# A change to a kernel

A Trainium2 kernel in raw Bass. Each change is traced through the code before it is run; then its result is given, and at the end why.

## The inputs

From the reference program:

~~~python
D_MODEL = 1024
BATCH = 1
SEQ = 2048
DEPTH = 2
DEC_BATCH = 8
DEC_SEQ = 8
PAST_LEN = 8192
PAGE_SIZE = 128
N_EVEN = (DEPTH + 1) // 2
N_ODD = DEPTH // 2
HEAD_DIM = 64
H_FOX = 8
H_RET = 8
FOX_W = H_FOX * HEAD_DIM
RET_W = H_RET * HEAD_DIM
MIX_W = FOX_W + RET_W
EVEN_IN = 3 * FOX_W + H_FOX + 3 * RET_W + MIX_W
EVEN_SPLITS = [FOX_W, 2 * FOX_W, 3 * FOX_W, 3 * FOX_W + H_FOX, 3 * FOX_W + H_FOX + RET_W, 3 * FOX_W + H_FOX + 2 * RET_W, 3 * FOX_W + H_FOX + 3 * RET_W]
Q_BLOCK = 128
RET_CHUNK = 128
ROPE_BASE = 10000.0
LRU_W = D_MODEL
LRU_BLOCKS = 8
LRU_BW = LRU_W // LRU_BLOCKS
CONV_W = 4
LRU_C = 8.0
PLE_DIM = 256
NORM_EPS = 1e-6
NEG_INF = -1e30
kernel_name = 'fox_retention_rglru_hybrid_step'
F32 = jnp.float32
~~~

The reference program's inputs, by name, type and shape:

~~~text
x_prompt: float32 [1, 2048, 1024]
x_sample: float32 [8, 8, 1024]
cache_fox_k: float32 [1, 640, 128, 8, 64]
cache_fox_v: float32 [1, 640, 128, 8, 64]
cache_fox_logf: float32 [1, 640, 128, 8]
page_table: int32 [8, 64]
state_ret: float32 [1, 8, 8, 64, 64]
state_lru_h: float32 [1, 8, 1024]
state_lru_conv: float32 [1, 8, 3, 1024]
p_prompt: float32 [2, 1, 2048, 256]
p_sample: float32 [2, 8, 8, 256]
norm_w: float32 [2, 1024]
w_in_even: float32 [1, 1024, 4104]
b_forget: float32 [1, 8]
ret_gn_w: float32 [1, 512]
w_out_even: float32 [1, 1024, 1024]
w_in_odd: float32 [1, 1024, 2048]
conv_w: float32 [1, 4, 1024]
conv_b: float32 [1, 1024]
gate_r_w: float32 [1, 8, 128, 128]
gate_r_b: float32 [1, 1024]
gate_i_w: float32 [1, 8, 128, 128]
gate_i_b: float32 [1, 1024]
lru_lambda: float32 [1, 1024]
w_out_odd: float32 [1, 1024, 1024]
ple_proj: float32 [2, 256, 1024]
ple_norm_w: float32 [2, 1024]
ple_gate_w: float32 [2, 1024, 1024]
final_norm_w: float32 [1024]
~~~

## The kernel

This version passes the check below. Parts that the changes do not touch are left out, as marked.

~~~python
from contextlib import ExitStack
import numpy as np
import concourse.bass as bass
from concourse import mybir
F32 = mybir.dt.float32
F32R = mybir.dt.float32r
I32 = mybir.dt.int32
ACT = mybir.ActivationFunctionType
ALU = mybir.AluOpType
AX = mybir.AxisListType
P = 128
D = 1024
KC = D // P
SEQ = 2048
NB, NS = 8, 8
ROWS = NB * NS
PT = SEQ // P
T = PT + 1
LAST = T - 1
H, HD = 8, 64
W = H * HD
G = 512
EVEN_IN = 7 * W + H + W
PLE = 256
PAGE = 128
# ... lines 26 to 28 left out
SLOTS = 4
QUAD = P // SLOTS
class Count:
    def __init__(self, sem, per=1, ahead=None):
        self.sem, self.per, self.ahead = sem, per, LEAD * per if ahead is None else ahead
    def at(self, t, j=None):
        j = self.per - 1 if j is None else j
        value = t * self.per + j + (self.ahead + 1)
        assert (value if isinstance(value, int) else value.min_val) > 0, (self.sem, t, j)
        return self.sem, value
def lead(eng, *counts):
    for c in counts:
        eng.sem_inc(c.sem, c.ahead)
class Phase:
# ... lines 43 to 48 left out
    def sb(self, name, shape, dt=F32):
        return self.ctx.enter_context(self.nc.sbuf_tensor(f"{self.name}_{name}", shape, dt))
    def ps(self, name, shape, dt=F32):
        return self.ctx.enter_context(self.nc.psum_tensor(f"{self.name}_{name}", shape, dt))
    def sem(self, name):
        self.sems.append(self.nc.alloc_semaphore(f"{self.name}_{name}"))
        return self.sems[-1]
    def count(self, name, per=1, ahead=None):
        return Count(self.sem(name), per, ahead)
def each_tile(eng, step, tiles=T, unroll=2, peel=3):
    pairs = (tiles - peel) // 2
    assert pairs * 2 + peel == tiles
    with eng.Fori(0, pairs) as i:
        for par in range(2):
            step(2 * i + par, i, par)
    for t in range(2 * pairs, tiles):
        step(t, t // 2, t % 2)
# ... lines 66 to 74 left out
    def __init__(self, ph, pieces, bufs, more=()):
# ... lines 76 to 97 left out
class GatesAside:
    def __init__(self, ph, io, weights, ps_two, ps_one, start):
        self.io, self.start, self.weights = io, start, weights
# ... lines 101 to 108 left out
        self.before = ph.sb("f_before", [P, P])
# ... lines 110 to 139 left out
    def at(self, t):
        return t - self.start if isinstance(t, int) and t >= self.start else None
    def load(self, sp):
        io = self.io
# ... lines 144 to 185 left out
    def on_scalar(self, act, t):
# ... lines 187 to 197 left out
        if 0 <= r < self.R:
# ... lines 199 to 201 left out
            act.copy(self.cut[:, 0].rearrange("p h (s i) -> p h s i", s=SLOTS), self.by_slot(self.rel)).then_inc(self.high, 1)
    def on_vector(self, dve, t):
# ... lines 204 to 213 left out
        if n == 2:
# ... lines 215 to 218 left out
            dve.tensor_tensor_scan(self.before[:, :], self.consts[:, 3, :], self.total[:, :], 0.0, ALU.mult, ALU.add).then_inc(self.f_step, 1)
# ... lines 220 to 240 left out
        if r < self.R:
# ... lines 242 to 248 left out
            dve.tensor_tensor_scan(self.incl[:, :, :].rearrange("p h k -> p (h k)"), self.keep[:, :, :].rearrange("p h k -> p (h k)"),
                                   self.lf[:, :, :].rearrange("p h k -> p (h k)"), 0.0, ALU.mult, ALU.add).then_inc(self.summed, 1)
# ... lines 251 to 271 left out
class AttentionTables:
    def __init__(self, ph, io):
        self.io = io
        self.ident = ph.sb("ident", [P, P])
        self.mask = ph.sb("mask", [P, P])
        self.mask_t = ph.sb("mask_t", [P, P])
# ... lines 278 to 283 stand in the diff
        groups = NB * io["n_pages"] // SLOTS
        self.quads = ph.sb("page_quads", [P, groups], I32)
# ... lines 286 to 288 left out
        self.rows_scaled = ph.sem("rows_scaled")
        self.rows_made = ph.sem("rows_made")
# ... lines 291 to 297 stand in the diff
                         (self.own[:, :, :], self.io["own_half"]), (self.keep[:, :], self.io["batch_keep"]),
                         (self.gathered[:, :, :], self.io["sum_rows"])]:
            sp.dma_start(dst, src).then_inc(self.samp_in, 16)
# ... lines 301 to 311 left out
def in_proj(nc, io, half):
    with ExitStack() as ctx:
        ph = Phase(nc, ctx, f"in{half}")
# ... lines 315 to 342 left out
        ident = ph.sb("ident", [P, P]) if first else None
# ... lines 344 to 355 left out
        consts_in = ph.sem("consts_in")
# ... lines 357 to 382 left out
        def _(sp):
            for s in u_stored + z_stored:
                sp.sem_inc(s, 16)
            if first:
                sp.dma_start(ident[:, :], io["identity"]).then_inc(consts_in, 16)
                sp.dma_start(nw[:, :], io["norm_w"][0:1, :].broadcast_to([P, D])).then_inc(consts_in, 16)
# ... lines 389 to 406 left out
            def step(t, i, par):
                if first and not static(t + 2, LAST):
                    sp.wait_ge(*xn_made.at(t))
                    sp.wait_ge(*evac[rot].at(t))
                    fetch(t + 2, par)
                if first:
                    sp.wait_ge(*lo_cut.at(t))
                    sp.dma_start(row(io["u_hi"], t), u_hi[:, par].rearrange("p k n -> p (k n)").bitcast(F32)).then_inc(u_stored[par], 16)
                    sp.dma_start(row(io["u_lo"], t), u_lo[:, par].rearrange("p k n -> p (k n)").bitcast(F32)).then_inc(u_stored[par], 16)
                for g in range(GN):
                    sp.wait_ge(*kept(g, t))
                    sp.dma_start(row(dests[g], t), z[:, g, :]).then_inc(z_stored[g], 16)
                if not first:
                    side.store(sp, t)
                if not first and not static(t + 2, LAST):
                    fetch(t + 2, par)
# ... lines 423 to 450 left out
            def step(t, i, par):
                if first and not static(t + 1, LAST):
                    norm(t + 1, i + par, 1 - par)
                    cut(t + 1, i + par, 1 - par)
                for g in by_act:
                    act.wait_ge(*z_done.at(t, g))
                    if g in gated:
                        act.wait_ge(*silu_made.at(t - 1, g - 2))
                        act.activation(half_z[:, g - 2, :], ps_z[:, g, :], ACT.Copy, scale=0.5)
                        act.activation(tanh_z[:, g - 2, :], ps_z[:, g, :], ACT.Tanh, scale=0.5).then_inc(evac[g].sem, 1)
                    else:
                        act.wait_ge(z_stored[g], 16 * (t + 1))
                        act.activation(z[:, g, :], ps_z[:, g, :], ACT.Copy, scale=HD ** -0.5 if first and g == 0 else 1.0).then_inc(evac[g].sem, 1)
                if not first:
                    side.on_scalar(act, t)
# ... lines 466 to 477 left out
                def step(t, i, par):
                    pool.wait_ge(*silu_made.at(t, 1))
                    pool.wait_ge(z_stored[3], 16 * (t + 1))
                    pool.tensor_tensor(z[:, 3, :], silu_z[:, :], gn[:, :], ALU.mult).then_inc(gate_weighed.sem, 1)
                    side.gather(pool, t)
# ... lines 483 to 549 left out
        def _(pe):
            lead(pe, turned, z_done)
            def turn(t):
# ... lines 553 to 571 left out
            def step(t, i, par):
                if first:
                    pe.wait_ge(*lo_cut.at(t))
                else:
                    pe.wait_ge(u_in[par], 32 * (i + 1))
                group(t, par, 0)
                group(t, par, 1)
                if first and not static(t + 1, LAST):
                    turn(t + 1)
                group(t, par, 2)
                group(t, par, 3)
                if not first:
                    side.on_tensor(pe, t)
# ... lines 585 to 588 left out
def sample_retention(nc, io, ahead):
    with ExitStack() as ctx:
        ph = Phase(nc, ctx, "prep")
        ident = ph.sb("ident", [P, P])
# ... lines 593 to 604 left out
        o_t = ph.sb("o_turned", [HD, H, ROWS])
# ... lines 606 to 608 left out
        ps_o = ph.ps("ps_o", [P, G])
# ... lines 610 to 624 left out
        added = ph.sem("added")
# ... lines 626 to 648 left out
        def _(pe):
# ... lines 650 to 661 left out
            for h in range(H):
                pe.matmul(ps_o[0:HD, h * ROWS:(h + 1) * ROWS], nat[:, 2, h * HD:(h + 1) * HD], sc[:, h, :], start=True, stop=False,
                          skip_group_check=True)
                for b in range(NB):
                    at = h * ROWS + b * NS
                    last = pe.matmul(ps_o[0:HD, at:at + NS], state[:, b, h, :], q_dec[:, h, b * NS:(b + 1) * NS], start=False, stop=b == NB - 1,
                                     skip_group_check=True)
# ... lines 669 to 671 left out
                if h >= 2:
                    pe.wait_ge(added, h - 1)
# ... lines 674 to 680 left out
        def _(act):
            for n in range(2):
                act.wait_ge(qk_done, n + 1)
                act.copy(qkt[:, n].rearrange("p h r -> p (h r)"), ps_t[0:HD, n, :]).then_inc(kept, 1)
            act.wait_ge(o_done, 1)
            act.copy(o_t[:, :, :].rearrange("p h r -> p (h r)"), ps_o[0:HD, :]).then_inc(o_kept, 1)
            act.wait_ge(back, 1)
            act.copy(out[:, :, :].rearrange("p h e -> p (h e)"), ps_b[0:ROWS, :]).then_inc(out_made, 1)
        @block.vector
        def _(dve):
# ... lines 691 to 703 left out
            for h in range(H):
# ... lines 705 to 709 left out
                dve.scalar_tensor_tensor(out=new[:, h % 2], in0=state[:, :, h, :], scalar=float(io["gamma_new"][h]),
                                         in1=ps_u[0:HD, h % 2, :].rearrange("p (b e) -> p b e", b=NB), op0=ALU.mult,
                                         op1=ALU.add).then_inc(added, 1)
            ahead.make_index(dve)
def attention(nc, io, tables):
    with ExitStack() as ctx:
        ph = Phase(nc, ctx, "att")
        GQ = SEQ // G
        B4 = G // P
        steps = sum(B4 * (g + 1) for g in range(GQ))
        MROW = 96
        NP = io["n_pages"]
        PAIRS = H // 2
# ... lines 723 to 726 left out
        HB = W // QUAD
        KR = 2
        assert KG * PAGE == G and NKG % KR == 0 and 2 * NVC == NKG and NB == H
        def group_of(s):
            g = next(g for g in range(GQ) if s < B4 * (g + 1) * (g + 2) // 2)
            return g, s - B4 * g * (g + 1) // 2
# ... lines 733 to 735 left out
        def fox_events(last):
            out, u = [], 0
            for s in range(steps + 2):
                if s < steps:
                    g, kt = group_of(s)
                    pair = [("score", g, s, kt)]
                    cost = 0.46 * cut_width(kt - B4 * g)
                    dt, n = (s + AHEAD) // steps, (s + AHEAD) % steps
                    if not (dt and last):
                        ng, b, c = looks(n)
# ... lines 746 to 754 stand in the diff
                    out.append((0.0, ("exp", *group_of(s)[:1], s, group_of(s)[1])))
                    if not (dt and last) and n == B4 * (ng + 1) * (ng + 2) // 2 - 1:
                        out.append((0.0, ("make_top", dt, ng)))
                    before = (s + AHEAD - 1) // steps, (s + AHEAD - 1) % steps
                    pg = looks(before[1])[0]
                    if s and not (before[0] and last) and before[1] == B4 * (pg + 1) * (pg + 2) // 2 - 1:
# ... lines 761 to 769 left out
        def cut_width(over):
            return 1.0 - 0.25 * max(over, 0)
# ... lines 772 to 853 left out
        nat = ph.sb("fox_natural", [P, 2, PT, HD])
        q_a = ph.sb("fox_q_a", [P, 2, SEQ], F32R)
# ... lines 856 to 867 stand in the diff
        ident, mask, mask_t = tables.ident, tables.mask, tables.mask_t
        sel, sel_new, causal, own = tables.sel, tables.sel_new, tables.causal, tables.own
        keep, gathered, consts_in = tables.keep, tables.gathered, tables.consts_in
# ... lines 871 to 882 left out
        kt = ph.sb("samp_kt", [P, 2, HB, PAGE])
# ... lines 884 to 904 left out
        ps_o = ph.ps("fox_ps_o", [P, G])
        ps_x = ph.ps("fox_ps_x", [P, G])
# ... lines 907 to 916 left out
            return ap.rearrange("p (n x q) -> p x n q", n=SLOTS, q=NS)
        head_in = ph.sem("head_in")
# ... lines 919 to 925 stand in the diff
        maxed = ph.count("maxed", steps)
        topped = ph.count("topped", GQ)
        top_high = ph.count("top_high", GQ)
        top_low = ph.count("top_low", GQ)
        top_turned = ph.count("top_turned", GQ)
        scored = ph.count("scored", steps)
# ... lines 932 to 937 stand in the diff
        normed = ph.count("normed", GQ)
        turned = ph.count("turned", 2 * GQ)
        high_kept = ph.count("high_kept", 2 * GQ)
        low_kept = ph.count("low_kept", 2 * GQ)
        doubled = ph.count("doubled", 2 * GQ)
        x_read = ph.sem("odd_bank_read")
        pool_set = ph.sem("pool_rows_set")
        pool_passed = ph.sem("pool_passed")
# ... lines 946 to 959 left out
        rows_kept = ph.count("s_rows_kept")
# ... lines 961 to 981 left out
        new_weighed = ph.count("s_new_weighed")
        totalled = ph.count("s_totalled")
# ... lines 984 to 989 stand in the diff
            def one(t, i, par, listed):
                for kind, *rest in listed:
                    if kind in handlers:
                        handlers[kind](t, i, par, *rest)
            def step(t, i, par):
                one(t, i, par, events[static(t, H - 2)])
            return one, step
# ... lines 997 to 1008 left out
        def _(sp):
            sp.sem_inc(stored, 16)
# ... lines 1011 to 1013 left out
            sp.wait_ge(tables.samp_in, 6 * 16)
# ... lines 1015 to 1018 left out
            def load_bias(b, c):
                for x in range(2):
                    sp.dma_start(rel[x * 2 * H:(x + 1) * 2 * H, c % 2, :].rearrange("p (g n k) -> p g n k", g=2, n=2).bitcast(F32),
                                 io["rel"][bass.ds(b, 1), x].rearrange("o (g h) (n m) k -> (o h n) g m k", g=2, n=SLOTS)[:, :, 2 * c:2 * c + 2, :])\
                        .then_inc(rel_in[c % 2], 16)
# ... lines 1024 to 1030 stand in the diff
                             io["neg_cum"][:, bass.ds(t, 1)].rearrange("n o t p -> n (o t p)")).then_inc(cum_in[par], 16)
            for c in range(2):
                load_bias(0, c)
# ... lines 1034 to 1037 left out
            def s_weigh(t, i, par, c, y):
# ... lines 1039 to 1041 left out
                sp.sem_inc(sp_passed, 1)
# ... lines 1043 to 1055 left out
            one, step = run({"s_weigh": s_weigh, "s_score": s_score})
# ... lines 1057 to 1059 left out
            def head(t, i, par):
                step(t, i, par)
                sp.wait_ge(*normed.at(t))
                if not static(t + 2, H - 1):
                    sp.wait_ge(*turned.at(t + 1))
                    fetch(t + 2, par)
                sp.dma_start(io["fo"][0:PT, :, bass.ds(t * HD, HD)].rearrange("t p d -> p t d"), out_sb[:, :, :]).then_inc(stored, 16)
            each_tile(sp, head, H, peel=2)
            sp.wait_ge(*out_kept.at(NB - 1))
            for copy in range(2):
                for h in range(H):
                    at = h // 2 * QUAD + h % 2 * NS
                    sp.dma_start(io["fo"][LAST, copy * ROWS:(copy + 1) * ROWS, h * HD:(h + 1) * HD].rearrange("(b t) d -> t b d", b=NB),
                                 out_s[at:at + NS, :, :]).then_inc(s_stored, 16)
            sp.wait_ge(s_stored, 2 * H * 16)
# ... lines 1075 to 1081 stand in the diff
            def load_new(b, par):
                pool.wait_ge(*new_weighed.at(b - 2))
                pool.dma_start(v_new[:, par, :], io["fv"][LAST, bass.ds(b * NS, NS), :]).then_inc(v_new_in[par], 16)
            def s_turn(t, i, par, n, p):
# ... lines 1086 to 1089 left out
                if n + KR == NKG:
                    pool.wait_ge(*rows_kept.at(b + 1))
                pool.sem_inc(pool_passed, 1)
# ... lines 1093 to 1095 left out
                    gather(b + 1, par, n + KR - NKG)
            def turn(t, i, par, dt, j, u):
                t, i, par = ahead(t, i, par, dt)
                c = slice((j // 2) * G, (j // 2 + 1) * G)
                pool.wait_ge(*high_kept.at(t, j))
                pool.wait_ge(*(doubled.at(t, j - 1) if j else doubled.at(t - 1)))
                pool.sem_inc(pool_passed, 1)
                if j % 2 == 0:
                    ins = pool.tensor_copy(q_b[0:HD, par, c], q_a[0:HD, par, c].bitcast(F32))
# ... lines 1105 to 1110 stand in the diff
                    pool.wait_ge(*k_turned.at(t))
                    pool.tensor_copy(rows_now[:, par, :], tables.rows[:, bass.ds((t + 2) * NKG, NKG)]).then_inc(rows_kept.sem, 1)
            pool.wait_ge(tables.rows_made, 1)
            pool.tensor_copy(rows_now[:, 0, :], tables.rows[:, 0:NKG]).then_inc(rows_kept.sem, 1)
            pool.tensor_copy(rows_now[:, 1, :], tables.rows[:, NKG:2 * NKG]).then_inc(rows_kept.sem, 1)
            pool.wait_ge(*rows_kept.at(1))
            for n in range(KR):
                gather(0, 0, n)
# ... lines 1119 to 1125 stand in the diff
        def _(act):
            lead(act, exped, o_copied, high_kept, placed, s_kept, s_exped, flip_kept, new_exped)
            act.sem_inc(x_read, OPEN)
            act.wait_ge(s_consts_in, 3 * 16)
            act.wait_ge(tables.samp_in, 6 * 16)
            act.copy(sel_r[:, :], sel[:, :]).then_inc(sel_cut, 1)
# ... lines 1132 to 1138 left out
            def top_keep(t, i, par, dt, g, u):
                t, i, par = ahead(t, i, par, dt)
                act.wait_ge(*top_turned.at(t, g))
                act.copy(q_b[MROW:MROW + 2, par, g * G:(g + 1) * G], ps_x[0:2, :]).then_inc(x_read, 1)
            def exps(t, i, par, g, s, kt):
# ... lines 1144 to 1154 stand in the diff
                dst = q_a if j % 2 == 0 else k_a
                act.copy(dst[0:HD, par, (j // 2) * G:(j // 2 + 1) * G], ps_x[0:HD, :]).then_inc(high_kept.sem, 1)
            def s_place(t, i, par):
# ... lines 1158 to 1162 left out
                act.copy(k_cur[:, bpar, :, :], turned_qk[:, 1, :, bass.ds(b * NS, NS)]).then_inc(placed.sem, 1)
            def s_keep(t, i, par, c):
# ... lines 1165 to 1167 left out
                act.copy(sc[:, c * G:(c + 1) * G], ps_s[:, :]).then_inc(s_kept.sem, 1)
            def s_exp(t, i, par, dt, c):
# ... lines 1170 to 1175 left out
                for g in range(2):
                    half = slice(g * G // 2, (g + 1) * G // 2)
# ... lines 1178 to 1181 left out
            def s_flip(t, i, par, c):
                act.wait_ge(*flipped.at(t, c))
                act.wait_ge(*s_weighed.at(t, 2 * (c - 2) + 1))
                act.copy(by_quarter(prob_t[:, c % 2, :]), ps_t[:, :].rearrange("p (x n q) -> p x n q", n=SLOTS, q=NS)).then_inc(flip_kept.sem, 1)
            def s_exp_new(t, i, par):
# ... lines 1187 to 1192 left out
            one, step = run({"top": top_keep, "exp": exps, "keep": copy_out, "turn": turn, "s_place": s_place, "s_keep": s_keep,
                             "s_exp": s_exp, "s_flip": s_flip, "s_exp_new": s_exp_new})
            one(-1, -1, 1, opening)
            each_tile(act, step, H, peel=2)
        @block.vector
# ... lines 1198 to 1204 stand in the diff
            dve.wait_ge(s_consts_in, 3 * 16)
            for n in range(2):
                dve.tensor_copy(spread_qk[:, n], nat_s[:, n, :].rearrange("p (b d) -> p b d", b=HB).unsqueeze(2).broadcast_to([ROWS, HB, SLOTS, QUAD]))\
                    .then_inc(spread_made, 1)
            dve.wait_ge(tables.samp_in, 6 * 16)
            dve.wait_ge(set_pe, 3)
            dve.tensor_copy(lf_t[:, :], ps_v[0:H, 0:ROWS]).then_inc(setup, 1)
            dve.wait_ge(setup, 1)
            dve.tensor_tensor_scan(cum_new[:, :], keep[:, :], lf_t[:, :], 0.0, ALU.mult, ALU.add).then_inc(setup, 1)
# ... lines 1214 to 1220 stand in the diff
                dve.wait_ge(*looked.at(t, n))
                if c == g:
                    dve.tensor_tensor(ps_n[:, w - P:w], ps_n[:, w - P:w], mask[:, :], ALU.add).then_inc(look_masked.sem, 1)
                    dve.wait_ge(*look_masked.at(t, b))
                if n == B4 * g * (g + 1) // 2:
                    dve.wait_ge(*topped.at(t - 1, g))
                dve.tensor_reduce(part_max[:, g, b % B4, c:c + 1], ps_n[:, 0:w], AX.X, ALU.max).then_inc(maxed.sem, 1)
            def make_top(t, i, par, dt, g):
                t, i, par = ahead(t, i, par, dt)
                dve.wait_ge(*maxed.at(t, sum(B4 * (x + 1) for x in range(g + 1)) - 1))
# ... lines 1231 to 1238 left out
            def mask_score(t, i, par, g, s, kt):
                if kt >= B4 * g:
                    r = (kt - B4 * g) * P
                    dve.wait_ge(*scored.at(t, s))
                    dve.tensor_tensor(ps_k[:, s % 2, r:r + P], ps_k[:, s % 2, r:r + P], mask_t[:, :], ALU.add).then_inc(score_masked.sem, 1)
            def norm(t, i, par, g, u):
                x = ps_x[:, :].rearrange("p (b n) -> p b n", b=B4)
                dve.wait_ge(*o_turned.at(t, g))
# ... lines 1247 to 1250 left out
                dve.tensor_tensor(out_sb[:, g * B4:(g + 1) * B4, :], x[:, :, 0:HD],
                                  inv[:, :].unsqueeze(2).broadcast_to([P, B4, HD]), ALU.mult).then_inc(normed.sem, 1)
                dve.wait_ge(*normed.at(t, g))
                dve.sem_inc(x_read, 1)
            def turn(t, i, par, dt, j, u):
# ... lines 1256 to 1258 left out
                dst = q_a[HD:P, par, c] if j % 2 == 0 else k_b[0:HD, par, c]
                high = (q_a if j % 2 == 0 else k_a)[0:HD, par, c].bitcast(F32)
                dve.tensor_tensor(dst, ps_x[0:HD, :], high, ALU.subtract).then_inc(low_kept.sem, 1)
                dve.wait_ge(*low_kept.at(t, j))
                dve.sem_inc(x_read, 1)
            def s_turn(t, i, par, n, p):
# ... lines 1265 to 1269 left out
                ins = dve.transpose(kt[:, n % 2, :, :].rearrange("p c (s i) -> p s c i", s=SLOTS)[:, p * two:(p + 1) * two],
                                    k_ring[:, n % KR, p * two * W:(p + 1) * two * W])
                if p == 1:
                    ins.then_inc(k_turned.sem, 1)
# ... lines 1274 to 1314 left out
            def s_total(t, i, par):
# ... lines 1316 to 1318 left out
                dve.tensor_reduce(totals[:, par, :], sums[:, :, :], AX.X, ALU.add).then_inc(totalled.sem, 1)
# ... lines 1320 to 1323 left out
            def s_rows(t, i, par):
# ... lines 1325 to 1328 left out
                dve.tensor_tensor(picked[:, :], masked[:, 0, :], masked[:, 1, :], ALU.add).then_inc(closing.sem, 1)
                dve.wait_ge(*closing.at(t, 2))
                dst = out_s[:, t, :] if isinstance(t, int) else out_s[:, bass.ds(t, 1), :].rearrange("p o d -> p (o d)")
                dve.tensor_scalar(dst, picked[:, :], inv_s[:, :], None, ALU.mult).then_inc(out_kept.sem, 1)
            one, step = run({"look": look, "make_top": make_top, "score": mask_score, "out": norm, "turn": turn, "s_turn": s_turn, "s_top": s_top,
                             "s_bias_new": s_bias_new, "s_peak": s_peak, "s_negate": s_negate, "s_stat": s_stat, "s_flip_new": s_flip_new,
                             "s_total": s_total, "s_invert": s_invert, "s_rows": s_rows})
            one(-1, -1, 1, opening)
            each_tile(dve, step, H, peel=2)
        @block.tensor
# ... lines 1339 to 1345 stand in the diff
                pe.wait_ge(spread_made, n + 1)
                for b in range(HB):
                    at = b % (HB // 2) * ROWS
                    last = pe.transpose(banks[2 * b // HB][:, at:at + ROWS], spread_qk[:, n, b].rearrange("p r d -> p (r d)"), ident[0:ROWS, 0:ROWS])
                last.then_inc(set_pe, 1)
            pe.wait_ge(bd_zeroed, 1)
            pe.transpose(ps_v[0:H, 0:ROWS], io["logf"][0:ROWS, LAST, :], ident[0:ROWS, 0:ROWS]).then_inc(set_pe, 1)
# ... lines 1353 to 1357 left out
            pe.wait_ge(qk_kept, 2)
            pe.wait_ge(bd_zeroed, 1)
# ... lines 1360 to 1366 stand in the diff
                    pe.wait_ge(*doubled.at(t))
                    pe.wait_ge(*low_kept.at(t))
                    pe.wait_ge(cum_in[par], 16 * (i + 1))
                pe.wait_ge(*(maxed.at(t, n - 1) if n else maxed.at(t - 1)))
                w = G if c < g else (b % B4 + 1) * P
# ... lines 1372 to 1381 left out
            def score(t, i, par, g, s, kt):
# ... lines 1383 to 1385 left out
                pe.wait_ge(*(exped.at(t, s - 2) if s >= 2 else exped.at(t - 1, s - 2 + steps)))
# ... lines 1387 to 1394 left out
            def weigh(t, i, par, g, s, kt):
                r = max(kt - B4 * g, 0) * P
                pe.wait_ge(*exped.at(t, s))
# ... lines 1398 to 1410 stand in the diff
                    pe.wait_ge(*x_free(t, u))
                t, i, par = ahead(t, i, par, dt)
                pe.wait_ge(head_in, 32 * (t + 1))
                pe.sem_inc(pe_passed, 1)
                for b in range(B4):
# ... lines 1416 to 1431 left out
            def s_flip(t, i, par, c):
# ... lines 1433 to 1438 left out
                pe.sem_inc(pe_passed, 1)
# ... lines 1440 to 1468 left out
            def s_flip_new(t, i, par):
                pe.wait_ge(*new_exped.at(t))
                pe.wait_ge(*flip_kept.at(t, 0))
                pe.sem_inc(pe_passed, 1)
# ... lines 1473 to 1475 left out
            def s_weigh_new(t, i, par):
                pe.wait_ge(*new_kept.at(t))
                pe.wait_ge(v_new_in[par], 16 * (i + 1))
                pe.sem_inc(pe_passed, 1)
# ... lines 1480 to 1490 left out
            def s_peak_turn(t, i, par):
# ... lines 1492 to 1494 left out
                pe.sem_inc(pe_passed, 1)
                pe.transpose(ps_t[0:2, 0:P], top_s[:, bpar, :], ident[:, :]).then_inc(peak_turned.sem, 1)
# ... lines 1497 to 1502 left out
            one, step = run({"look": look, "top": turn_top, "score": score, "weigh": weigh, "out": turn_out, "turn": turn,
# ... lines 1504 to 1507 left out
def retention(nc, io, held):
    with ExitStack() as ctx:
        ph = Phase(nc, ctx, "ret")
        PAIRS = H // 2
        QB = 5
        DB = 3
        ident = ph.sb("ident", [P, P])
# ... lines 1515 to 1528 left out
        o_t = ph.sb("o_turned", [P, PAIRS, P])
# ... lines 1530 to 1540 left out
        ps_o = ph.ps("ps_o", [P, PAIRS, P])
# ... lines 1542 to 1544 left out
        consts_in = ph.sem("consts_in")
# ... lines 1546 to 1562 left out
        added = ph.count("added")
# ... lines 1564 to 1679 left out
            def step(t):
                act.wait_ge(*var_made.at(t))
                act.activation(var[:, 2, :], var[:, 1, :], ACT.Sqrt).then_inc(rooted.sem, 1)
                if prompt(t + 3):
                    place(t + 3)
                weights.make_high(act, *next_piece(t, 1))
                if prompt(t + 1):
                    keep_o(t + 1)
                act.wait_ge(*a_turned.at(t))
                act.wait_ge(a_stored[t % 2], 32 * (t // 2 + 1))
                act.copy(a_hi[:, t % 2, :], ps_a[:, :]).then_inc(a_high.sem, 1)
                if t < LAST:
                    square(t + 1)
# ... lines 1693 to 1733 left out
            def step(t):
                dve.wait_ge(*squared.at(t))
                dve.tensor_reduce(var[:, 0, :], sq[:, :, :], AX.X, ALU.add).then_inc(var_sum.sem, 1)
                dve.wait_ge(*var_sum.at(t))
                dve.tensor_scalar(var[:, 1, :], var[:, 0, :], 1.0 / HD, EPS, ALU.mult, ALU.add).then_inc(var_made.sem, 1)
                if prompt(t):
                    add_update(t)
                dve.wait_ge(*rooted.at(t))
                dve.reciprocal(var[:, 3, :], var[:, 2, :]).then_inc(inverted.sem, 1)
                dve.wait_ge(*inverted.at(t))
                dve.tensor_tensor(normed[:, :, :], centred_rows(t), var[:, 3, :].unsqueeze(2).broadcast_to([P, H, HD]), ALU.mult)\
                    .then_inc(normed_rows.sem, 1)
                dve.wait_ge(*normed_rows.at(t))
                dve.wait_ge(gate_in[t % 2], 48 * (t // 2 + 1))
                dve.wait_ge(*a_turned.at(t - 2))
                dve.tensor_tensor(gated[:, t % 2, W:], normed[:, :, :].rearrange("p h e -> p (h e)"), gate[:, t % 2, W:], ALU.mult)\
                    .then_inc(gated_rows.sem, 1)
                if t:
                    cut(t - 1)
                if prompt(t + 2):
                    decay_scores(t + 2)
                if prompt(t + 3):
                    decay_q(t + 3)
# ... lines 1757 to 1766 left out
        def _(pe):
# ... lines 1768 to 1785 left out
            def attend(t):
# ... lines 1787 to 1790 left out
                for a in range(PAIRS):
                    pe.matmul(ps_o[:, a, :], state[:, a].rearrange("p n e -> p (n e)"), q_dec[:, t % DB, a, :], start=a == 0, stop=False,
                              skip_group_check=True)
# ... lines 1794 to 1840 left out
        self.ph = ph
# ... lines 1842 to 1851 left out
def tail(nc, io, layer, held=None):
    with ExitStack() as ctx:
        ph = Phase(nc, ctx, f"tail{layer}")
# ... lines 1855 to 1864 left out
        ident = ph.sb("ident", [P, P])
# ... lines 1866 to 1889 left out
        ps_o = ph.ps("ps_o", [P, 2, G])
        ps_g = ph.ps("ps_g", [P, 2, G])
        ps_t = ph.ps("ps_t", [P, 2, G])
        consts_in = ph.sem("consts_in")
# ... lines 1894 to 1924 left out
        def half(ap, g):
# ... lines 1926 to 1953 left out
            def step(t, i, par):
                if not static(t + 2, LAST):
                    sp.wait_ge(*p_turned.at(t))
                    fetch_p(t + 2, par)
                if first:
                    sp.wait_ge(*h2_made.at(t))
                    sp.dma_start(row(io["h"], t), h[:, par, :]).then_inc(h_stored[par], 16)
                    sp.wait_ge(*u_low.at(t))
                    sp.dma_start(row(io["u_hi"], t), u_hi[:, :].bitcast(F32)).then_inc(out_stored, 16)
                    sp.dma_start(row(io["u_lo"], t), u_lo[:, :].bitcast(F32)).then_inc(out_stored, 16)
                else:
                    sp.wait_ge(*u_made.at(t))
                    sp.dma_start(row(io["y"], t), e[:, :]).then_inc(out_stored, 16)
                if not static(t + 2, LAST):
                    sp.wait_ge(*u_made.at(t))
                    if first:
                        sp.wait_ge(h_stored[par], 16 * (i + 2))
                    sp.wait_ge(*out_done.at(t))
                    fetch(t + 2, par)
# ... lines 1973 to 1997 left out
            def step(t, i, par):
                for g in range(2):
                    act.wait_ge(*gate_done.at(t, g))
                    act.activation(ps_g[:, g, :], ps_g[:, g, :], ACT.Tanh, scale=0.5).then_inc(tanhed.sem, 1)
                act.wait_ge(*h2_made.at(t))
                act.activation(e[:, :], h[:, par, :], ACT.Square, accum_out=stat[:, 4:5]).then_inc(h2_squared.sem, 1)
                act.wait_ge(*h2_mean.at(t))
                act.activation(stat[:, 6:7], stat[:, 5:6], ACT.Sqrt).then_inc(h2_root.sem, 1)
                if first:
                    for g in range(2):
                        act.wait_ge(*u_turned.at(t, g))
                        act.wait_ge(out_stored, 32 * (t + 1))
                        act.copy(half(u_hi, g), ps_t[:, g, :]).then_inc(u_high.sem, 1)
                if not static(t + 1, LAST):
                    cut_h1(t + 1, i + par, 1 - par)
                if not static(t + 2, LAST):
                    cut_p(t + 2, i + 1, par)
                if not static(t + 1, LAST):
                    square_e(t + 1, i + par, 1 - par)
# ... lines 2017 to 2101 left out
        def _(pe):
# ... lines 2103 to 2130 left out
            def turn(src, done, free):
# ... lines 2132 to 2153 left out
            def step(t, i, par):
                gate(t)
                if not static(t + 1, LAST):
                    out_proj(t + 1, i + par, 1 - par)
                if first:
                    turn(e, u_turned, [[u_made.at(t), h1_low.at(t, g), u_low.at(t - 1, g)] for g in range(2)])
                if not static(t + 1, LAST):
                    proj(t + 1, 1 - par, 0)
                    turn_h1(t + 1, 1 - par)
                if not static(t + 2, LAST):
                    turn_p(t + 2, i + 1, par)
                if not static(t + 1, LAST):
                    proj(t + 1, 1 - par, 1)
# ... lines 2167 to 2173 left out
def lru(nc, io):
    with ExitStack() as ctx:
        ph = Phase(nc, ctx, "lru")
# ... lines 2177 to 2196 left out
        ident = ph.sb("ident", [P, P])
# ... lines 2198 to 2224 left out
        ps_x = ph.ps("ps_x", [P, 2, G])
# ... lines 2226 to 2228 left out
        consts_in = ph.sem("consts_in")
# ... lines 2230 to 2239 left out
        rows_kept = ph.sem("rows_kept")
# ... lines 2241 to 2411 left out
            def step(t, i, par):
                for b in range(BH):
                    if b + 1 < BH:
                        keep(t, i, par, b + 1)
                    elif t < END:
                        if t + 1 == END:
                            keep_rows(END)
                        keep(t + 1, i + par, 1 - par, 0)
                    gate(t, i, par, b)
                    cut(t, i, par, b)
                    if t == LG:
                        later_high(b)
# ... lines 2424 to 2510 left out
            def step(t, i, par):
                for b in range(BH):
                    if b + 1 < BH:
                        convolve(t, i, par, b + 1)
                    elif t < END:
                        convolve(t + 1, i + par, 1 - par, 0)
                    recur(t, i, par, b)
                    if t == LG:
                        later_low(b)
# ... lines 2520 to 2522 left out
        def _(pe):
# ... lines 2524 to 2533 left out
            def turn_rows(t, b):
                for n, (bank, done, free) in enumerate([(ps_x, x_done, x_kept), (ps_g, g_done, silu_made)]):
                    pe.wait_ge(rows_kept, 2 * side(t) + n + 1)
                    pe.wait_ge(*before(free, t, b, 2))
                    pe.transpose(bank[:, b % 2, 0:ROWS], new_rows[:, n, b * P:(b + 1) * P], ident[0:ROWS, 0:ROWS]).then_inc(done.sem, 1)
# ... lines 2539 to 2564 left out
            def step(t, i, par):
                for b in range(BH):
                    if b + 1 < BH:
                        project(t, i, par, b + 1)
                    elif t < END:
                        project(t + 1, i + par, 1 - par, 0)
                    gate(t, i, par, b)
            pe.wait_ge(consts_in, 96)
            project(0, 0, 0, 0)
            each_group(step)
def trunk(nc, io):
    with ExitStack() as ctx:
# ... lines 2577 to 2580 left out
        with ExitStack() as over:
            tables = AttentionTables(Phase(nc, over, "att_tables"), io)
# ... lines 2583 to 2592 left out
def tables(n_pages):
# ... lines 2594 to 2600 left out
    c["identity"] = np.eye(P)
    c["centre"] = np.kron(np.eye(2), np.eye(HD) - 1.0 / HD)
    c["upper"] = np.triu(np.ones((P, P)))
    c["ones"] = np.ones((P, P))
# ... lines 2605 to 2610 stand in the diff
    slab = np.arange(P)
    head, quarter, new = slab // QUAD, slab // NS % SLOTS, slab % NS
    heads = [(np.arange(H)[:, None] == SLOTS * g + head[None]) for g in range(2)]
    c["slab_heads"] = np.stack(heads, axis=1)
    c["slab_rows"] = np.tile(np.arange(P // NS)[:, None] == (slab // NS)[None], (2, 1))
# ... lines 2616 to 2673 left out
    io = {k: nc.dram_tensor(k, list(v.shape), mybir.dt.from_np(v.dtype), kind="ExternalInput").ap() for k, v in arrays.items()}
# ... lines 2675 to 2690 left out
~~~

## The check

Each version is built for the chip and then run in the instruction-level simulator with its race detector on. The run must end, and the outputs must be finite and agree with the reference within bounds. A version can fail by a data race, a semaphore race, a deadlock, NaN or inf, wrong values, a read of memory that it has not written, or a refusal by the build. The simulator fills memory that was never written with NaN and refuses most reads of bytes that still belong to an earlier tile.

## Change 1, to the kernel above

~~~diff
--- before.py
+++ after.py
@@ -278,6 +278,7 @@
         self.sel = ph.sb("sel", [4 * H, P])
         self.sel_new = ph.sb("sel_new", [H, 2, P])
         self.causal = ph.sb("causal", [P, NS])
+        self.fold = ph.sb("fold", [P, HD + 1])
         self.own = ph.sb("own_half", [P, 2, HD])
         self.keep = ph.sb("keep", [H, ROWS])
         self.gathered = ph.sb("sum_rows", [P, 2, P])
@@ -291,7 +292,7 @@
         self.consts_in = ph.sem("consts_in")
         self.samp_in = ph.sem("samp_consts_in")
     def load(self, sp):
-        for dst, name in [(self.ident, "identity"), (self.mask, "causal_bias"), (self.mask_t, "causal_bias_t")]:
+        for dst, name in [(self.ident, "identity"), (self.mask, "causal_bias"), (self.mask_t, "causal_bias_t"), (self.fold, "fold")]:
             sp.dma_start(dst[:, :], self.io[name]).then_inc(self.consts_in, 16)
         for dst, src in [(self.sel[:, :], self.io["slab_rows"]),
                          (self.sel_new[:, :, :], self.io["slab_heads"]), (self.causal[:, :], self.io["causal_slab"]),
@@ -746,9 +747,9 @@
                         pair.append(("look", dt, ng, b, c, n))
                         cost += 0.46
                     out.append((cost, *pair))
-                if s >= 2:
+                if s % 2 and s >= 3:
                     g, kt = group_of(s - 2)
-                    out.append((0.87 * cut_width(kt - B4 * g), ("weigh", g, s - 2, kt)))
+                    out.append((0.5 * (cut_width(kt - 1 - B4 * g) + cut_width(kt - B4 * g)), ("weigh", g, s - 3, kt - 1), ("weigh", g, s - 2, kt)))
                     if kt == B4 * (g + 1) - 1:
                         out.append((0.0, ("keep", g)))
                 if s < steps:
@@ -856,12 +857,13 @@
         q_b = ph.sb("fox_q_b", [P, 2, SEQ], F32R)
         k_a = ph.sb("fox_k_a", [P, 2, SEQ], F32R)
         k_b = ph.sb("fox_k_b", [P, 2, SEQ], F32R)
-        v = ph.sb("fox_v_one", [P, 2, PT, HD + 1])
+        v = ph.sb("fox_v", [P, 2, PT, HD])
+        prob_sum = ph.sb("fox_prob_sum", [P, 2, G])
         prob = ph.sb("fox_prob", [P, 4, G])
         part_max = ph.sb("fox_part_max", [P, GQ, B4, GQ])
         top = ph.sb("fox_top", [P, B4])
         neg_top = ph.sb("fox_neg_top", [P, B4, 2], F32R)
-        o_t = ph.sb("fox_o_t", [HD + 1, G])
+        o_t = ph.sb("fox_o_t", [P, G])
         inv = ph.sb("fox_inv", [P, B4])
         out_sb = ph.sb("fox_out", [P, PT, HD])
         pages = ph.sb("samp_pages", [1, NB * NP], I32)
@@ -919,7 +921,6 @@
         v_in = [ph.sem(f"v_in{c}") for c in range(2)]
         cum_in = [ph.sem(f"cum_in{c}") for c in range(2)]
         rows_set = ph.sem("rows_set")
-        ones_set = ph.sem("ones_set")
         stored = ph.sem("stored")
         looked = ph.count("looked", steps)
         look_masked = ph.count("look_masked", PT)
@@ -932,6 +933,7 @@
         score_masked = ph.count("score_masked", PT)
         exped = ph.count("exped", steps, 4)
         weighed = ph.count("weighed", steps, 4)
+        added = ph.count("added", steps - GQ)
         o_copied = ph.count("o_copied", GQ)
         o_turned = ph.count("o_turned", GQ)
         inverted = ph.count("inverted", GQ)
@@ -984,6 +986,10 @@
         stat_moved = ph.count("s_stat_moved")
         closing = ph.count("s_closing", 3, 6)
         out_kept = ph.count("s_out_kept")
+        def added_at(t, s):
+            s = s if s >= 0 else s + steps
+            g, kt = group_of(s)
+            return added.at(t, s - (g + 1) + (kt == 0))
         def x_free(t, u):
             return x_read, t * XU + (XU + u)
         def run(handlers):
@@ -1024,7 +1030,7 @@
             def fetch(t, par, rows_ready=()):
                 for n, name in enumerate(["fq", "fk"]):
                     sp.dma_start(nat[:, n], io[name][0:PT, :, bass.ds(t * HD, HD)].rearrange("t p d -> p t d")).then_inc(head_in, 16)
-                sp.dma_start(v[:, par, :, 0:HD], io["fv"][0:PT, :, bass.ds(t * HD, HD)].rearrange("t p d -> p t d")).then_inc(v_in[par], 16)
+                sp.dma_start(v[:, par, :, :], io["fv"][0:PT, :, bass.ds(t * HD, HD)].rearrange("t p d -> p t d")).then_inc(v_in[par], 16)
                 for done in rows_ready:
                     sp.wait_ge(done, 1)
                 sp.dma_start(k_b[HD:HD + 2, par, :].bitcast(F32),
@@ -1075,7 +1081,7 @@
             sp.wait_ge(stored, 16 + 16 * H)
         @block.gpsimd
         def _(pool):
-            lead(pool, doubled, rows_kept)
+            lead(pool, doubled, rows_kept, added)
             def gather(b, par, n):
                 pool.indirect_dma_start(k_ring[:, n % KR, :], None, io["cache_k"],
                                         bass.IndirectOffsetOnAxis(ap=rows_now[:, par, n:n + 1], axis=0)).then_inc(kp_in[n % KR], 16)
@@ -1105,6 +1111,20 @@
                 else:
                     ins = pool.tensor_copy(k_a[HD:P, par, c], k_a[0:HD, par, c].bitcast(F32))
                 ins.then_inc(doubled.sem, 1)
+            def add(t, i, par, g, s, kt):
+                if kt == 0:
+                    return
+                r, out = max(kt - B4 * g, 0) * P, prob_sum[:, g % 2, :]
+                pool.wait_ge(*exped.at(t, s))
+                if kt == 1:
+                    pool.wait_ge(*(o_turned.at(t, g - 2) if g >= 2 else o_turned.at(t - 1, g - 2 + GQ)))
+                    if r:
+                        pool.tensor_copy(out[:, 0:r], prob[:, (s - 1) % 4, 0:r])
+                    ins = pool.tensor_tensor(out[:, r:G], prob[:, (s - 1) % 4, r:G], prob[:, s % 4, r:G], ALU.add)
+                else:
+                    pool.wait_ge(*added.at(t, s - (g + 1) - 1))
+                    ins = pool.tensor_tensor(out[:, r:G], out[:, r:G], prob[:, s % 4, r:G], ALU.add)
+                ins.then_inc(added.sem, 1)
             def s_exp_new(t, i, par):
                 load_new(t, par)
                 if not static(t, NB - 3):
@@ -1119,7 +1139,7 @@
             set_rows(pool, 1, pool_set)
             pool.wait_ge(s_consts_in, 3 * 16)
             pool.wait_ge(tables.samp_in, 6 * 16)
-            one, step = run({"turn": turn, "s_turn": s_turn, "s_exp_new": s_exp_new})
+            one, step = run({"turn": turn, "exp": add, "s_turn": s_turn, "s_exp_new": s_exp_new})
             one(-1, -1, 1, opening)
             each_tile(pool, step, H, peel=2)
         @block.scalar
@@ -1144,11 +1164,12 @@
                 r = max(kt - B4 * g, 0) * P
                 act.wait_ge(*(score_masked.at(t, kt) if kt >= B4 * g else scored.at(t, s)))
                 act.wait_ge(*(weighed.at(t, s - 4) if s >= 4 else weighed.at(t - 1, s - 4 + steps)))
+                act.wait_ge(*added_at(t if s >= 4 else t - 1, s - 4))
                 act.activation(prob[:, s % 4, r:G], ps_k[:, s % 2, r:G], ACT.Exp).then_inc(exped.sem, 1)
             def copy_out(t, i, par, g):
                 act.wait_ge(*weighed.at(t, sum(B4 * (x + 1) for x in range(g + 1)) - 1))
                 act.wait_ge(*(o_turned.at(t, g - 1) if g else o_turned.at(t - 1)))
-                act.copy(o_t[:, :], ps_o[0:HD + 1, :]).then_inc(o_copied.sem, 1)
+                act.copy(o_t[:, :], ps_o[:, :]).then_inc(o_copied.sem, 1)
             def turn(t, i, par, dt, j, u):
                 t, i, par = ahead(t, i, par, dt)
                 act.wait_ge(*turned.at(t, j))
@@ -1198,7 +1219,6 @@
         def _(dve):
             lead(dve, look_masked, maxed, topped, top_high, top_low, score_masked, inverted, normed, low_kept,
                  k_turned, s_maxed, new_biased, new_maxed, s_topped, most_made, neg_made, negated, new_kept, totalled, closing, out_kept)
-            dve.memset(v[:, :, :, HD:HD + 1], 1.0).then_inc(ones_set, 1)
             set_rows(dve, 0, rows_set)
             dve.memset(ps_v[:, :], 0.0)
             dve.memset(q_blk[:, :, :, :], 0.0).then_inc(bd_zeroed, 1)
@@ -1214,7 +1234,7 @@
             dve.wait_ge(set_pe, 4)
             dve.tensor_tensor(bias_new[:, :, :, :], causal[:, :].unsqueeze(1).unsqueeze(1).broadcast_to([P, 2, NB, NS]),
                               ps_v[:, 0:2 * ROWS].rearrange("p (g b s) -> p g b s", g=2, b=NB), ALU.subtract).then_inc(setup, 1)
-            dve.wait_ge(consts_in, 48)
+            dve.wait_ge(consts_in, 64)
             def look(t, i, par, dt, g, b, c, n):
                 t, i, par = ahead(t, i, par, dt)
                 w = G if c < g else (b % B4 + 1) * P
@@ -1339,7 +1359,7 @@
         def _(pe):
             lead(pe, looked, top_turned, scored, weighed, o_turned, turned,
                  s_scored, new_scored, peak_turned, back_turned, flipped, s_weighed, new_flipped, new_weighed, stat_moved)
-            pe.wait_ge(consts_in, 48)
+            pe.wait_ge(consts_in, 64)
             pe.wait_ge(s_consts_in, 3 * 16)
             pe.wait_ge(tables.samp_in, 6 * 16)
             for n, banks in enumerate([(ps_t, ps_s), (ps_n, ps_x)]):
@@ -1360,7 +1380,6 @@
             pe.wait_ge(setup, 3)
             pe.wait_ge(rows_set, 2)
             pe.wait_ge(pool_set, 2)
-            pe.wait_ge(ones_set, 1)
             def look(t, i, par, dt, g, b, c, n):
                 t, i, par = ahead(t, i, par, dt)
                 if n == 0:
@@ -1398,13 +1417,18 @@
                 if kt == 0:
                     pe.wait_ge(v_in[par], 16 * (i + 1))
                     pe.wait_ge(*(o_copied.at(t, g - 1) if g else o_copied.at(t - 1)))
-                pe.matmul(ps_o[0:HD + 1, r:G], v[:, par, kt, :], prob[:, s % 4, r:G],
-                          start=kt == 0, stop=kt == B4 * (g + 1) - 1).then_inc(weighed.sem, 1)
+                half = slice(kt % 2 * HD, kt % 2 * HD + HD)
+                pe.matmul(ps_o[half, r:G], v[:, par, kt, :], prob[:, s % 4, r:G],
+                          start=kt < 2, stop=kt >= B4 * (g + 1) - 2, skip_group_check=True).then_inc(weighed.sem, 1)
             def turn_out(t, i, par, g, u):
                 pe.wait_ge(*x_free(t, u))
                 pe.wait_ge(*o_copied.at(t, g))
                 for b in range(B4):
-                    last = pe.transpose(ps_x[:, b * P:b * P + HD + 1], o_t[:, b * P:(b + 1) * P], ident[0:HD + 1, 0:HD + 1])
+                    pe.matmul(ps_x[:, b * P:b * P + HD], o_t[:, b * P:(b + 1) * P], tables.fold[:, 0:HD], start=True, stop=True)
+                pe.wait_ge(*added.at(t, sum(B4 * (x + 1) - 1 for x in range(g + 1)) - 1))
+                for b in range(B4):
+                    last = pe.matmul(ps_x[:, b * P + HD:b * P + HD + 1], prob_sum[:, g % 2, b * P:(b + 1) * P], tables.fold[:, HD:HD + 1],
+                                     start=True, stop=True)
                 last.then_inc(o_turned.sem, 1)
             def turn(t, i, par, dt, j, u):
                 if not (isinstance(t, int) and t < 0 and j == 0):
@@ -2605,6 +2629,7 @@
     c["scan_mask"] = np.broadcast_to(np.arange(P) % PT != 0, (P, P))
     c["causal_bias"] = np.where(np.tril(np.ones((P, P))) > 0, 0, -1e30)
     c["causal_bias_t"] = c["causal_bias"].T
+    c["fold"] = np.concatenate([np.tile(np.eye(HD), (2, 1)), np.ones((P, 1))], axis=1)
     page = page_order(n_pages)
     c["later_pages"] = np.kron(np.eye(P // n_pages), page[:, None] >= page[None])
     c["head_keep"] = np.broadcast_to(np.arange(PAGE) != 0, (P, H, PAGE))
~~~

### Trace

1. Hunks in order.
 - `fold` [128, 65] is added in SBUF and loaded on `consts_in`, which now ends at 64.
 - `fox_events` emits weighs in pairs at odd s.
 - `v` loses its ones column, `prob_sum` [128, 2, 512] is new, and `o_t` grows to 128 partitions.
 - `ones_set` goes, with its memset and its wait.
 - Semaphore `added` (36 per head) and helper `added_at` are new.
 - The `fv` load fills all of `v`.
 - Pool leads `added` and gains handler `add` on "exp".
 - `exps` waits on `added_at`, and `copy_out` copies all of `ps_o`.
 - The DVE and PE constant waits become 64.
 - `weigh` writes one half of `ps_o` by the parity of kt; `turn_out` uses matmuls with `fold` and `prob_sum`.
 - `c["fold"]` is the host table.

2. Constants. `load` now issues four DMAs of 16 on `consts_in`, so 64 is the full count, and both `wait_ge(consts_in, 64)` agree. The table is two stacked 64x64 identities plus a ones column, shape [128, 65], which matches the tile. PE waits 64 before any `fold` read. `ones_set` loses its declaration, increment and only wait shown together. Closed.

3. Event pairing. GQ=4 and B4=4 give group sizes 4, 8, 12, 16, so steps=40, with starts at s=0, 4, 12, 24. All starts are even, so an odd s-2 always has odd kt. At s=3 the pair is weigh 0, 1; at s=5 it is 2, 3, and kt=3 emits "keep" for g=0; at s=41, the last pass of `range(42)`, it is 38, 39. All 40 are covered once. Does exp s find weigh s-4 emitted in time? For s=4, weigh 0 came at pass 3; for s=5, weigh 1 came at pass 3; for s=39, weigh 35 came at pass 37. No cycle appears here.

4. Count `added`. It has one increment per kt≥1. In g=0, s=1, 2, 3 give `s-(g+1)` = 0, 1, 2. In g=1, s=5 gives 3; in g=3, s=39 gives 35. The total is 36 = steps-GQ. For kt=0, `added_at` adds one: s=4 gives 4-2+1=3, which is the add at s=5 that reads `prob[(s-1)%4]`. So the slot is freed only after the add that really reads it. For s<4, `t - 1` with s+36 is used: s=0 gives step 36, g=3, index 32. At t=0 the ahead lead makes those values already met. Closed.

5. Pool `add`. At s=1, g=0, r=128: it waits exped(0, 1), which covers step 0 because ScalarE is strict FIFO. It copies columns 0:128 from slot 0 and adds columns 128:512 of slots 0 and 1. The copy carries no increment. Is it finished when the add increments? The two write disjoint columns, each Q7 core takes its own partitions in turn and reaches the second instruction after its share of the first, and the add completes only when all eight cores have. Next, s=2 waits `added` 0, r=256, in place; s=3 adds 384:512. For g=2, kt=1 at s=13, r=0, the wait is on o_turned g-2=0, which used the same `prob_sum` slot 0. For g=0 it waits on the previous head's g=2. All operands are SBUF, so the bar on PSUM operands does not stop Pool. The denominators in `prob_sum` are therefore fully written for all 512 columns.

6. `weigh` banks. kt even writes `ps_o[0:64]`, quadrants 0 and 1; kt odd writes `ps_o[64:128]`, quadrants 2 and 3. The stationary `v[:, par, kt, :]` is [128, 64] and output start 64 is a legal column tile. `start=kt < 2` clears bits once per half: the Trainium skill's PSUM page says `first_mm` clears the bank only on the quadrants written, so kt=1 does not spoil the open sum of kt=0. Flags are sound between halves.

7. Do the starts cover every column that is later read? The range is `r:G` with `r = max(kt - B4 * g, 0) * P`. For g≥1, kt=0 and kt=1 both have r=0, so both halves are written over 0:512. For g=0, kt=0 has r=0 and covers rows 0:64 fully. For g=0, kt=1 has r=128: rows 64:128 are written only in columns 128:512. kt=3 has r=384. Nothing in group 0 writes `ps_o[64:128, 0:128]`. The Pool path knows this case (`if r:` copies those columns), but PE has no counterpart.

8. Follow the read. `copy_out` for g=0 waits weighed index 3, then runs `act.copy(o_t[:, :], ps_o[:, :])` over 128 partitions and 512 columns, including rows 64:128, columns 0:128. On head t=0 this is the first group, so none of groups 1 to 3 has written there yet. Before the change `ps_o` was used as `[0:HD + 1, ...]` by `weigh` and `copy_out`. The printed DVE setup memsets `ps_v` and `q_blk`, not `ps_o`; the setup transposes go to ps_t, ps_s, ps_n, ps_x, ps_v. No printed line or added line of the diff clears that block. The bytes were never written by this tensor; they hold only what an earlier phase's PSUM tensor left, or NaN.

9. Consequence if the read were let through. `turn_out` multiplies `o_t[:, 0:128]` by `fold[:, 0:64]`, so ps_x row q, column d becomes even[d]+odd[d], and the odd part is the stale block. On t≥1 that block holds group 3 of the previous head's odd sums, because `first_mm` clears bits and not data. The first 128 prompt rows of every later head would then be wrong, so no initial content of the bank saves the result.

10. Remaining places. In `turn_out`, four [128, 64] fold matmuls each have their own `start` and lie in one bank with nothing accumulating, so clearing bits is harmless; the four N=1 matmuls wait `added` at index 2, 9, 20, 35 for g=0..3, each group's last add. `o_t` reuse waits on `o_turned`, incremented by the last of them, and PE matmuls complete in order. SBUF growth is 4096+260-128 bytes plus nothing for `o_t` (free size unchanged), about 4.1 KiB per partition; the total cannot be formed from the printed lines.

11. Weighing. The synchronisation and counts of the new adds hold up, and the build has no refused operand in the printed lines. The certain fault is the uncovered block `ps_o[64:128, 0:128]` in group 0, read by ScalarE's full-bank copy on the first head. The read itself comes before any NaN or wrong value can reach an output, so a read of unwritten or earlier-tile PSUM is forecast first; wrong values are the alternative if old bytes in the bank are accepted.

Verdict before the run: it reads memory that it has not written, or goes out of bounds (chance of passing: 4 in 100).

### Result

The version read memory that it had not written, or went out of bounds.

~~~text
RuntimeError: Attempt to read data for psum tensor att_fox_ps_o (id: 14) accessed memory that's potentially conflicting with
  - in1_ps_z (line 52, 
~~~

## Trying a fix

Steps 7 and 8 found this fault. The refused read of `att_fox_ps_o`, still holding bytes of `in1_ps_z`, is `act.copy(o_t[:, :], ps_o[:, :])` meeting `ps_o[64:128, 0:128]` in group 0. The fix here is to let copy and fold both leave out that block, which has no odd term.

~~~diff
--- before.py
+++ after.py
@@ -1170,5 +1170,8 @@
                 act.wait_ge(*weighed.at(t, sum(B4 * (x + 1) for x in range(g + 1)) - 1))
                 act.wait_ge(*(o_turned.at(t, g - 1) if g else o_turned.at(t - 1)))
-                act.copy(o_t[:, :], ps_o[:, :]).then_inc(o_copied.sem, 1)
+                lo = 0 if g else P
+                if lo:
+                    act.copy(o_t[0:HD, 0:lo], ps_o[0:HD, 0:lo])
+                act.copy(o_t[:, lo:G], ps_o[:, lo:G]).then_inc(o_copied.sem, 1)
             def turn(t, i, par, dt, j, u):
                 t, i, par = ahead(t, i, par, dt)
@@ -1425,5 +1428,6 @@
                 pe.wait_ge(*o_copied.at(t, g))
                 for b in range(B4):
-                    pe.matmul(ps_x[:, b * P:b * P + HD], o_t[:, b * P:(b + 1) * P], tables.fold[:, 0:HD], start=True, stop=True)
+                    rows = P if g or b else HD
+                    pe.matmul(ps_x[:, b * P:b * P + HD], o_t[0:rows, b * P:(b + 1) * P], tables.fold[0:rows, 0:HD], start=True, stop=True)
                 pe.wait_ge(*added.at(t, sum(B4 * (x + 1) - 1 for x in range(g + 1)) - 1))
                 for b in range(B4):
~~~

For `g == 0` the copy now reads rows 0:64 of columns 0:128 and all rows of 128:512, all written by kt 0 and 1. The first fold matmul contracts over 64 rows, so stale odd sums of a previous head stay out too. The uncounted first copy is covered by ScalarE's queue order before the counted one. No semaphore count or allocation changes. The remaining risk is a fault hidden behind the first, in Pool's adds or the reordered weighs. Chance of passing: 77 in 100.

The patched version failed with a data race.

~~~text
RaceCondition: Serialization hazard (Pool instruction with Q7 core 4 writing SBUF partitions 64-79 then Pool instruction with Q7 core 0 writing SBUF partitions 64-79): the earlier instruction is Pool instruction #78 and engine Pool is only synchronized with Pool instructions through #77 when the current instruction issues; two Q7 cores both reading, or both writing, the same 16 SBUF partitions at the same time can corrupt data and hang the Pool engine (seen on trn2 hardware). Make the Pool engine wait for the earlier instruction's completion before it issues the current one.
Earlier instruction:
I-8744 :  PL TensorTensor wait:S[att_added]>=R[Pool_tmp_8741] out=[dt.float32@att_fox_prob_sum_set+640:[[1024, 128], [1, 384]]] in=[dt.float32@att_fox_prob_sum_set+640:[[1024, 128], [1, 384]], dt.float32@att_fox_prob_set+640:[[2048, 128], [1, 384]]] op=AluOpType.add  update:S[att_added]++1
[cut]
~~~

### A second try, on top of the first

The read fault is gone; another that it hid shows. Earlier instruction #78 adds at offset 640, width 384, from probability slot 1: `g` 1, `s` 9. Its core 4 writes partitions 64-79. Pool is synchronized only through #77. The current instruction is cut off; writing 64-79 with core 0 fits `turn`'s odd copy into `k_a[HD:P, par, c]`, whose cores count from partition 64. Its waits on `high_kept` and `doubled` cover no recent add, so the new `add` handler set the hazard off. The reverse order has the same slip: an add can follow that copy with only `exped` and older `added` values awaited. Each needs a wait on the other's completion. Waits directly behind both increments supply it wherever the event list places them, since `turn` receives no step number.

~~~diff
--- before.py
+++ after.py
@@ -1112,4 +1112,5 @@
                     ins = pool.tensor_copy(k_a[HD:P, par, c], k_a[0:HD, par, c].bitcast(F32))
                 ins.then_inc(doubled.sem, 1)
+                pool.wait_ge(*doubled.at(t, j))
             def add(t, i, par, g, s, kt):
                 if kt == 0:
@@ -1126,4 +1127,5 @@
                     ins = pool.tensor_tensor(out[:, r:G], out[:, r:G], prob[:, s % 4, r:G], ALU.add)
                 ins.then_inc(added.sem, 1)
+                pool.wait_ge(*added.at(t, s - (g + 1)))
             def s_exp_new(t, i, par):
                 load_new(t, par)
~~~

Pool now waits for each add and each doubling copy to finish before issuing anything else, so neither order leaves two cores on partitions 64-79. Index `s - (g + 1)` gives 0 for `s` 1 and 35 for `s` 39, matching the increments. Each wait asks only for an increment already issued, so it adds no cycle. What remains is an unrelated Pool instruction in left-out lines, or a value or ordering fault not yet reached. Chance of passing: 80 in 100.

The patched version passed the check.

The run confirms that both faults reported are gone; the patched version was not run on a chip. The printed message alone does not settle "`g` 1, `s` 9": `g` 3, `s` 37 has the same offset, width and slot. "Only `exped` and older `added`" is false at kt=1, where `o_turned` is awaited. The waits cure the hazard but over-order: they also follow `q_b` copies and adds with no `k_a` copy next, giving up Pool overlap between those instructions.

## Why change 1 failed

For the first fault the deciding rule, refusing a read of an earlier tile's bytes, is the check's own. The older kernel was protected because its single accumulator had r=0 at kt=0, so every column it copied was written.

The second rule is about Pool. The Q7 cores are counted from the start partition of the operand, and a core goes on to the next instruction when its own share is done. The Trainium skill's GPSIMD page says that consecutive Pool instructions are no barrier between cores. Before the change no full-height add stood beside the copy into `k_a[HD:P]`.

A chip would be harmed (not run). `first_mm` clears bits and not data, by the PSUM page of the Trainium skill. From head 1 on, the block holds group 3's odd sums of the previous head, and the fold would add them to the first 128 prompt rows. Two cores on the same 16 partitions are a real hazard on trn2 as well.

The trace in hindsight. The forecast of the first failure was right. Steps 7 and 8 decided it. The recount agrees: group starts 0, 4, 12, 24; 36 adds; last-add indices 2, 9, 20, 35; growth 4096+260-128 = 4228 bytes. The result settles the choice in step 8 between NaN and an earlier tensor's bytes.

Step 11 went too far in saying that the synchronisation of the new adds holds up. Step 5 compared the cores only within the add's own two instructions, both starting at partition 0, and never against Pool's odd `turn` copies, whose output starts at 64; the second run failed there. The patched version keeps the copy without an increment that step 5 reasoned about, and it passed. The wrong values of step 9 are removed by the shorter first fold matmul, which leaves out the odd half for the first 128 columns of group 0.

To carry over. When one PSUM accumulator is split in halves by the parity of the loop index, check that each half's own matmuls write every column that is read from that half, above all in the causal group where the start column grows with the index. A one-time memset does not protect later rounds, because `first_mm` leaves old data in place. When work is added to Pool, compare the start partitions of its operands with those of the Pool instructions around it: where two operands that are both read, or both written, differ in start and their partitions overlap, two cores can meet on the same partitions, and the later instruction must be ordered after the earlier one's completion. Different starts alone do no harm: the `q_b` copy on partitions 0 to 63 and the `k_a` copy's write to 64 to 127 share none.
